# A change to a kernel

A Trainium2 kernel in Tile. Each change is traced through the code before it is run; then its result is given, and at the end why.

## The inputs

From the reference program:

~~~python
D_MODEL = 1024
BATCH = 1
SEQ = 2048
DEPTH = 1
DEC_BATCH = 8
DEC_SEQ = 16
PAST_LEN = 1024
CHUNK = 64
D_SSM = D_MODEL // 2
SSM_CH = 16
SSM_GROUPS = D_SSM // SSM_CH
SSM_STATE = 64
D_ATTN = D_MODEL - D_SSM
HEAD_DIM = 64
N_HEADS = D_ATTN // HEAD_DIM
PAST_CHUNKS = 8
BAND = PAST_CHUNKS + 1
REL_CLIP = 128
N_REL = 2 * REL_CLIP + 1
EPS = 1e-6
NEG_INF = -1e30
DT_MIN = 1e-3
DT_MAX = 1e-1
SPLITS = [D_SSM, 2 * D_SSM, 2 * D_SSM + D_ATTN, 2 * D_SSM + 2 * D_ATTN, 2 * D_SSM + 3 * D_ATTN]
D_IN = 2 * D_SSM + 4 * D_ATTN
kernel_name = "hymba_s5_chunkband_stream_step"
_drawn_inputs = setup_inputs
def setup_inputs(seed: int = 0) -> dict:
    key = jax.random.key(seed)
    ks = jax.random.split(key, 24)
    f32 = jnp.float32
    kv_rows = min(PAST_CHUNKS * CHUNK, PAST_LEN)
    nrm = lambda k, shp: jax.random.normal(k, shp, f32)
    a_im_base = math.pi * jnp.arange(SSM_STATE, dtype=f32)
    return {
        "x_prompt": nrm(ks[0], (BATCH, SEQ, D_MODEL)),
        "x_sample": nrm(ks[1], (DEC_BATCH, DEC_SEQ, D_MODEL)),
        "cache_k": nrm(ks[2], (DEPTH, DEC_BATCH, kv_rows, N_HEADS, HEAD_DIM)),
        "cache_v": nrm(ks[3], (DEPTH, DEC_BATCH, kv_rows, N_HEADS, HEAD_DIM)),
        "state_ssm_re": 0.1 * nrm(ks[4], (DEPTH, DEC_BATCH, SSM_GROUPS, SSM_STATE)),
        "state_ssm_im": 0.1 * nrm(ks[5], (DEPTH, DEC_BATCH, SSM_GROUPS, SSM_STATE)),
        "norm_gain": 1.0 + 0.05 * nrm(ks[6], (DEPTH, D_MODEL)),
        "w_in": nrm(ks[7], (DEPTH, D_MODEL, D_IN)) * D_MODEL ** -0.5,
        "ssm_a_re": -0.5 + 0.01 * nrm(ks[8], (DEPTH, SSM_GROUPS, SSM_STATE)),
        "ssm_a_im": a_im_base + 0.01 * nrm(ks[9], (DEPTH, SSM_GROUPS, SSM_STATE)),
        "ssm_b_re": nrm(ks[10], (DEPTH, SSM_GROUPS, SSM_STATE, SSM_CH)) * (2 * SSM_CH) ** -0.5,
        "ssm_b_im": nrm(ks[11], (DEPTH, SSM_GROUPS, SSM_STATE, SSM_CH)) * (2 * SSM_CH) ** -0.5,
        "ssm_c_re": nrm(ks[12], (DEPTH, SSM_GROUPS, SSM_CH, SSM_STATE)) * SSM_STATE ** -0.5,
        "ssm_c_im": nrm(ks[13], (DEPTH, SSM_GROUPS, SSM_CH, SSM_STATE)) * SSM_STATE ** -0.5,
        "ssm_d": nrm(ks[14], (DEPTH, SSM_GROUPS, SSM_CH)),
        "ssm_log_dt": jax.random.uniform(ks[15], (DEPTH, SSM_GROUPS), f32, math.log(DT_MIN), math.log(DT_MAX)),
        "w_glu": nrm(ks[16], (DEPTH, D_SSM, 2 * D_SSM)) * D_SSM ** -0.5,
        "q_norm_gain": 1.0 + 0.05 * nrm(ks[17], (DEPTH, HEAD_DIM)),
        "k_norm_gain": 1.0 + 0.05 * nrm(ks[18], (DEPTH, HEAD_DIM)),
        "rel_bias": 0.1 * nrm(ks[19], (DEPTH, N_HEADS, N_REL)),
        "w_out": nrm(ks[20], (DEPTH, D_MODEL, D_MODEL)) * D_MODEL ** -0.5,
    }
def setup_inputs(seed=0):
    import zlib
    import numpy as np
    out = dict(_drawn_inputs(seed))
    spreads = {}
    factors = {'ssm_a_re': 3.896,
     'ssm_c_re': 4.059,
     'ssm_c_im': 3.899,
     'q_norm_gain': 8.0,
     'rel_bias': 8.0}
    for name, (base, spread) in spreads.items():
        noise = np.random.default_rng([zlib.crc32(name.encode()), seed]).standard_normal(out[name].shape)
        drawn = base * np.exp(spread * noise) if base else spread * noise
        out[name] = __import__('jax').numpy.asarray(drawn.astype(out[name].dtype))
    for name, factor in factors.items():
        out[name] = (out[name] * factor).astype(out[name].dtype)
    return out
~~~

## The kernel

This version passes the check below. Parts that the changes do not touch are left out, as marked.

~~~python
import math
from contextlib import ExitStack
import concourse.bass as bass
import concourse.tile as tile
from concourse import mybir
F32 = mybir.dt.float32
F32R = mybir.dt.float32r
I32 = mybir.dt.int32
AF = mybir.ActivationFunctionType
OP = mybir.AluOpType
AX = mybir.AxisListType
PSUM = bass.MemoryType.PSUM
DRAM = bass.MemoryType.DRAM
NT = 17
TILES = [16] + list(range(16))
NG, CH, NS = 32, 16, 64
# ... lines 17 to 20 left out
NH, HD = 8, 64
EPS = 1e-6
GB = 4
# ... lines 24 to 26 left out
def fv(ap):
    return ap.bitcast(F32)
def ap_of(t, offset, pat):
    return bass.AP(tensor=t.tensor, offset=t.offset + offset, ap=pat)
class Build:
    def __init__(self, tc, I, O):
        self.tc, self.nc, self.I, self.O = tc, tc.nc, I, O
        self.flags = {}
        self.stacks = []
    def pool(self, st, name, bufs=1, side="left", space=None):
# ... lines 37 to 41 left out
        return st.enter_context(self.tc.tile_pool(**kw))
    def consts(self, st):
        nc, I = self.nc, self.I
# ... lines 45 to 48 left out
        self.u_d = d.tile([NT * 128, 512], F32, name="u_d")
# ... lines 50 to 52 left out
        self.vp_d = d.tile([2048, NH, 2, 64], F32, name="vp_d")
        self.vs_d = d.tile([128, 512], F32, name="vs_d")
        self.ga_d = d.tile([NT * 128, 512], F32, name="ga_d")
        self.gs_d = d.tile([NT * 128, 512], F32, name="gs_d")
        self.mt_d = d.tile([NT, 128, 8, 128], F32, name="mt_d")
# ... lines 58 to 64 left out
        self.nhalf = c.tile([128, 8], F32, name="nhalf")
        nc.vector.memset(self.nhalf, -0.5)
# ... lines 67 to 70 left out
        self.kgrow = c.tile([128, 64], F32, name="kgrow")
# ... lines 72 to 74 left out
        self.ksd = d.tile([128, 4, 128], F32, name="ksd")
        self.qsd = d.tile([128, 4, 128], F32, name="qsd")
    def late_consts(self):
        nc, I = self.nc, self.I
# ... lines 79 to 82 left out
        nc.sync.dma_start(self.kgrow, ap_of(I["k_norm_gain"], 0, [[0, 128], [1, 64]]))
        self.bias_line()
    PASSES = [("u", "k"), ("v", "q"), ("ga", "gs")]
    NAMES = ["u", "gs", "q", "k", "v", "ga"]
    NR = 5
    def open_fg(self, st):
        self.wp = self.pool(st, "w")
        self.hp = self.pool(st, "h", bufs=2)
        self.ev = self.pool(st, "ev", bufs=2)
        I = self.I
        self.chunks = []
        for ps in range(3):
            for gi in range(2):
                c = 512 * self.NAMES.index(self.PASSES[ps][gi])
                self.chunks += [((ps, gi, k), I["w_in"][128 * k:128 * k + 128, c:c + 512], k) for k in range(8)]
        for f in (1, 0):
            self.chunks += [((3, f, k), I["w_glu"][128 * k:128 * k + 128, 512 * f:512 * f + 512], None) for k in range(4)]
        for f in (0, 1):
            self.chunks += [((4, f, k), I["w_out"][128 * k:128 * k + 128, 512 * f:512 * f + 512], None) for k in range(8)]
        self.raws = {}
        self.W = {}
        self.step = 0
# ... lines 105 to 110 stand in the diff
            self.nc.sync.dma_start(raw, self.chunks[n][1])
            self.raws[n] = raw
    def conv_w(self):
        nc = self.nc
        n = self.nconv
        self.nconv += 1
        key, _, k = self.chunks[n]
        raw = self.raws.pop(n)
        hi = self.wp.tile([128, 512], F32R, tag="whi", name="whi", bufs=16)
        lo = self.wp.tile([128, 512], F32R, tag="wlo", name="wlo", bufs=16)
        if k is None:
            nc.scalar.activation(out=hi, in_=raw, func=AF.Copy)
            nc.vector.tensor_sub(lo, raw, fv(hi))
        else:
            gcol = self.gain[:, k:k + 1]
            nc.scalar.activation(out=hi, in_=raw, func=AF.Copy, scale=gcol)
            nc.vector.scalar_tensor_tensor(lo, raw, gcol, fv(hi), op0=OP.mult, op1=OP.subtract)
        self.W[key] = (hi, lo)
        self.load_w(n + self.NR)
    def due(self, start, gap, n):
        self.cq += [start + gap * j for j in range(n)]
    def tick(self):
        self.step += 1
# ... lines 134 to 144 stand in the diff
        mm(z, a, whi, start=first, stop=False)
        mm(z, a, wlo, start=False, stop=False)
        mm(z, b, whi, start=False, stop=last)
    def inproj(self):
        nc, I, tc = self.nc, self.I, self.tc
        wp, hp, ev = self.wp, self.hp, self.ev
# ... lines 151 to 157 stand in the diff
            if i >= len(seq):
                return
            ps, t = seq[i]
            raw = hp.tile([128, 8, 128], F32, tag="xraw", name="xraw", bufs=1)
            w = 8 // parts
            for j in range(parts):
                nc.sync.dma_start(raw[:, w * j:w * j + w], I["xT"][t][:, w * j:w * j + w])
# ... lines 165 to 169 left out
            if ps == 0:
                xt = xp.tile([128, 1024], F32, tag="xtok", name="xtok")
                nc.sync.dma_start(xt, x3[t])
            XR[i] = raw, xt
        def sumsq(i):
            t = seq[i][1]
            xt = XR.pop(i)[1]
            if xt is not None:
                nc.scalar.activation(out=xt, in_=xt, func=AF.Square, accum_out=self.ss[:, t:t + 1])
                r = self.rstd[:, t:t + 1]
                nc.gpsimd.tensor_scalar(r, self.ss[:, t:t + 1], 1.0 / 1024, EPS, op0=OP.mult, op1=OP.add)
                nc.gpsimd.tensor_tensor(out=r, in0=r, in1=self.nhalf[:, 0:1], op=OP.pow)
                nc.gpsimd.tensor_scalar(self.hrstd[:, t:t + 1], r, 0.5, None, op0=OP.mult)
            dma_h(i + 1)
        def split_h(i, parts=1):
            raw = XR[i][0]
            hi = hp.tile([128, 8, 128], F32R, tag="hhi", name="hhi")
            lo = hp.tile([128, 8, 128], F32R, tag="hlo", name="hlo")
            w = 8 // parts
            for j in range(parts):
                c = slice(w * j, w * j + w)
                nc.scalar.activation(out=hi[:, c], in_=raw[:, c], func=AF.Copy)
                nc.vector.tensor_sub(lo[:, c], raw[:, c], fv(hi[:, c]))
                if parts > 1:
# ... lines 194 to 246 stand in the diff
                gcol = (self.kg2 if g == "k" else self.qg2)[:, 0:1]
# ... lines 248 to 263 stand in the diff
            o = ev.tile([128, 512], F32, tag="plain", name="plain")
# ... lines 265 to 272 stand in the diff
        while self.nconv < 16:
            self.conv_w()
            if self.nconv == 8:
                sumsq(0)
            if self.nconv == 10:
                self.late_consts()
        for ps in range(3):
            for ti, t in enumerate(TILES):
                last = ti == NT - 1
                if last:
                    self.due(self.step + 4, 1.25, 16 if ps < 2 else 8)
                for gi in range(2):
                    g = passes[ps][gi]
                    z = self.psm.tile([128, 512], F32, tag="mm", name="z")
                    for k in range(8):
                        self.busy = bool(self.cq)
                        self.mm3(z, hs[0][:, k], hs[1][:, k], W[ps, gi, k], k == 0, k == 7)
                        if gi == 0 and k == 1:
                            if ps == 2 and last:
                                while not self.flags.get("y"):
                                    yield 500
                                self.glu_load(0)
                            else:
                                nxt = conv_h(ps * NT + ti + 1)
                        self.tick()
                        if ps == 2 and last and gi == 1 and k == 3:
                            self.glu_tr(0)
# ... lines 300 to 311 stand in the diff
        k = pool.tile([128, w], F32, tag="ek", name="ek")
        r = pool.tile([128, w], F32, tag="er", name="er")
        p = pool.tile([128, w], F32, tag="ep", name="ep")
        ki = pool.tile([128, w], I32, tag="eki", name="eki")
        l2e = 1.4426950408889634
# ... lines 317 to 319 left out
        ts(k, k, MAGIC, None, op0=OP.subtract)
# ... lines 321 to 329 left out
        stt(out, p, 1.0, fv(ki), op0=OP.add, op1=OP.mult)
    def s5(self):
        nc, I, tc = self.nc, self.I, self.tc
# ... lines 333 to 336 left out
        ps = self.pool(st, "s5ps", side="right", space=PSUM)
# ... lines 338 to 344 left out
        X = cp.tile([128, NG, CH], F32, name="X")
        Xs = cp.tile([128, NG, CH], F32, name="Xs")
        PB = cp.tile([128, 1280], F32, name="PB")
        C1 = PB[:, 0:512].rearrange("p (g h) -> p g h", g=NG)
        C2 = PB[:, 512:1024].rearrange("p (g h) -> p g h", g=NG)
        h0 = PB[:, 1024:1280].rearrange("p (g b) -> p g b", g=NG)
        ArD = cp.tile([128, NG, 9], F32, name="ArD")
        AiD = cp.tile([128, NG, 9], F32, name="AiD")
        ArS = cp.tile([128, NG, 9], F32, name="ArS")
        AiS = cp.tile([128, NG, 9], F32, name="AiS")
        cb = cp.tile([128, NG, 32], F32, name="cb")
        sb = cp.tile([128, NG, 32], F32, name="sb")
        AH0 = cp.tile([128, NG, NB], F32, name="AH0")
        AH0s = cp.tile([128, NG, NB], F32, name="AH0s")
        rho = cp.tile([128, NG], F32, name="rho")
        FINp = cp.tile([128, NG], F32, name="FINp")
# ... lines 361 to 379 left out
        are, aim, ldt = PA[:, 0:32], PA[:, 32:64], PA[:, 64:96]
# ... lines 381 to 387 left out
        tt(lr, dt, are, op=OP.mult)
# ... lines 389 to 401 left out
        ll, a, ra, e, th, tl = tiny("ll"), tiny("a"), tiny("ra"), tiny("e"), tiny("th"), tiny("tl")
# ... lines 403 to 410 left out
        tt(th, a, e, op=OP.add)
        ts(th, th, MAGIC12, MAGIC12, op0=OP.add, op1=OP.subtract)
        tt(tl, a, th, op=OP.subtract)
# ... lines 414 to 417 left out
        for lo, n, base, step in ((0, 9, 0, 1), (9, 16, 8, 8), (25, 16, 0, 128)):
# ... lines 419 to 463 left out
        ts(nr, ArD[:, :, 1], 1.0, None, op0=OP.subtract)
        tt(den, are, are, op=OP.mult)
# ... lines 466 to 469 left out
        tt(fr, nr, are, op=OP.mult)
# ... lines 471 to 473 left out
        tt(fi, A1i, are, op=OP.mult)
        tt(t0, nr, aim, op=OP.mult)
        tt(fi, fi, t0, op=OP.subtract)
# ... lines 477 to 479 left out
        shc = [128, NG, CH]
        T1 = pp.tile(shc, F32, name="T1")
        frb = fr[:, :, None].to_broadcast(shc)
        fib = fi[:, :, None].to_broadcast(shc)
        tt(X, B1, frb, op=OP.mult)
        tt(T1, B2, fib, op=OP.mult)
        tt(X, X, T1, op=OP.add)
# ... lines 487 to 489 left out
        tt(Xs, Xs, T1, op=OP.subtract)
        yield 500
        shb = [128, NG, NB]
        T2 = pp.tile(shb, F32, name="T2")
        a8 = ArD[:, :, 8:9].to_broadcast(shb)
        i8 = AiS[:, :, 8:9].to_broadcast(shb)
# ... lines 496 to 500 left out
        tt(AH0s, AH0s, T2, op=OP.subtract)
        yield 500
        pst.close()
        while not self.flags.get("u"):
            yield None
        mp = self.pool(st, "s5m", side="right", bufs=2)
        Tm = []
        for i in range(2):
            t = cp2 = mp.tile([128, GB, 128], F32, name=f"T{i}", bufs=1)
# ... lines 510 to 516 stand in the diff
            sha = [128, GB, 9, CH]
            ca = mp.tile(sha, F32, tag="CA", name="CA", bufs=3)
            tmp = mp.tile(sha, F32, tag="btmp", name="btmp", bufs=1)
            tt(ca, C1[:, gs, None, :].to_broadcast(sha), ArS[:, gs, :, None].to_broadcast(sha), op=OP.mult)
            tt(tmp, C2[:, gs, None, :].to_broadcast(sha), AiD[:, gs, :, None].to_broadcast(sha), op=OP.mult)
            tt(ca, ca, tmp, op=OP.subtract)
            CA[b] = ca
            shv = [128, GB, 8, CH]
            vb = mp.tile(shv, F32, tag="bt", name="VBp", bufs=1)
            tmp2 = mp.tile(sha, F32, tag="btmp", name="btmp", bufs=1)
            t2 = tmp2[:, :, 0:8]
            tt(vb, X[:, gs, None, :].to_broadcast(shv), ArD[:, gs, 7::-1, None].to_broadcast(shv), op=OP.mult)
            tt(t2, Xs[:, gs, None, :].to_broadcast(shv), AiS[:, gs, 7::-1, None].to_broadcast(shv), op=OP.mult)
            tt(vb, vb, t2, op=OP.add)
            VBp[b] = vb
        def build_b(b):
            gs = slice(b * GB, (b + 1) * GB)
            pv = ps.tile([128, GB, 128], F32, tag="ut", name="pv")
            for g in range(GB):
                nc.tensor.transpose(pv[:, g], VBp[b][:, g].rearrange("p j h -> p (j h)"), self.ident)
            vb = mp.tile([128, GB, 128], F32, tag="VB", name="VB")
            nc.scalar.activation(out=vb, in_=pv, func=AF.Copy)
            VB[b] = vb
        def build_c(b):
            pk = ps.tile([16, GB, 128], F32, tag="ut", name="pk")
# ... lines 542 to 552 stand in the diff
        U, P, UT, HP = {}, {}, {}, {}
        def load_u(b, i):
            c0, n = BLK[i]
            u = mp.tile([128, L, GB * CH], F32, tag="U", name="U", bufs=3)
            nc.sync.dma_start(u[0:n], u4[c0:c0 + n, :, b * GB * CH:(b + 1) * GB * CH])
            U[b, i] = u
        def perm_u(b, i):
            n = BLK[i][1]
            u = U.pop((b, i))
            o = mp.tile([128, GB, L, CH], F32, tag="P", name="P")
            src = u[0:n].rearrange("p j (g h) -> p g j h", g=GB)
            nc.scalar.activation(out=o[0:n], in_=src, func=AF.Copy)
            P[b, i] = o.rearrange("p g j h -> p g (j h)")
        def step_a(b, i):
            c0, n = BLK[i]
            if i == 0:
                UT[b] = mp.tile([128, GB, 272], F32, tag="UT", name="UT")
                HP[b] = mp.tile([128, GB, 273], F32, tag="HP", name="HP")
                nc.vector.memset(HP[b][:, :, 0:1], 0.0)
                nc.vector.tensor_copy(HP[b][:, :, 257:273].rearrange("p g (b k) -> p g b k", k=2)[:, :, :, 0],
                                      h0[:, b * GB:(b + 1) * GB, :])
            p = ps.tile([128, GB, 128], F32, tag="ut", name="ut")
            o = P.pop((b, i))
            for g in range(GB):
                nc.tensor.transpose(p[:, g, 0:n], o[0:n, g], self.ident[0:n, 0:n])
            nc.scalar.activation(out=UT[b][:, :, c0:c0 + n], in_=p[:, :, 0:n], func=AF.Copy)
        def feed(n):
            def blk(m):
                return m // 3, m % 3
            if n + 3 < 3 * NBATCH:
                load_u(*blk(n + 3))
            if n + 1 < 3 * NBATCH:
                perm_u(*blk(n + 1))
            if n < 3 * NBATCH:
                step_a(*blk(n))
        def tables(q):
            sh = [128, 16, 16]
            co = mp.tile(sh, F32, tag="cos", name="cos", bufs=4)
            si = mp.tile(sh, F32, tag="sin", name="sin", bufs=4)
            tmp = mp.tile(sh, F32, tag="ttmp", name="ttmp", bufs=1)
            def bb(x):
                return x[:, q, None, 0:16].to_broadcast(sh)
            def aa(x):
                return x[:, q, 16:32, None].to_broadcast(sh)
            gtt(out=co, in0=aa(cb), in1=bb(cb), op=OP.mult)
            gtt(out=tmp, in0=aa(sb), in1=bb(sb), op=OP.mult)
            gtt(out=co, in0=co, in1=tmp, op=OP.subtract)
            tmp = mp.tile(sh, F32, tag="ttmp", name="ttmp", bufs=1)
            gtt(out=si, in0=aa(sb), in1=bb(cb), op=OP.mult)
            gtt(out=tmp, in0=aa(cb), in1=bb(sb), op=OP.mult)
            gtt(out=si, in0=si, in1=tmp, op=OP.add)
            return co.rearrange("p a b -> p (a b)"), si.rearrange("p a b -> p (a b)")
        VV, TB, GG = {}, {}, {}
# ... lines 606 to 609 left out
        def step_swap(b, g):
            v = VV[b, g]
            vs = mp.tile([128, 272], F32, tag="vs", name="vs")
            nc.scalar.activation(out=vs[0:64], in_=v[64:128], func=AF.Copy)
            nc.scalar.activation(out=vs[64:128], in_=v[0:64], func=AF.Copy)
            VV[b, g] = v, vs
        def step_rot(b, g):
            q = b * GB + g
            v, vs = VV.pop((b, g))
            co, si = TB.pop(q)
            t1 = mp.tile([128, 256], F32, tag="t1", name="t1", bufs=1)
            t2 = mp.tile([128, 256], F32, tag="t2", name="t2", bufs=1)
            G = mp.tile([128, 256], F32, tag="G", name="G")
            tt(t1, co, v[:, 0:256], op=OP.mult)
            hp = HP[b][:, g, 257:273].rearrange("p (b k) -> p b k", k=2)
            v2 = v[:, 256:272].rearrange("p (b k) -> p b k", k=2)
            vs2 = vs[:, 256:272].rearrange("p (b k) -> p b k", k=2)
            x8 = mp.tile([128, NB], F32, tag="x8", name="x8")
            tt(t2, si, vs[:, 0:256], op=OP.mult)
            tt(hp[:, :, 1], v2[:, :, 0], AH0[:, q], op=OP.add)
            tt(t1, t1, t2, op=OP.add)
            stt(FINs[:, :, q], hp[:, :, 1], ArD[:, q, 8:9], v2[:, :, 1], op0=OP.mult, op1=OP.add)
            nc.vector.tensor_tensor_scan(G, rho[:, q:q + 1].to_broadcast([128, 256]), t1, 0.0, op0=OP.mult, op1=OP.add)
# ... lines 633 to 635 left out
        def step_gs(b, g):
            G, co, si = GG[b, g]
            Gs = mp.tile([128, 256], F32, tag="Gs", name="Gs", bufs=1)
            nc.scalar.activation(out=Gs[0:64], in_=G[64:128], func=AF.Copy)
            nc.scalar.activation(out=Gs[64:128], in_=G[0:64], func=AF.Copy)
            GG[b, g] = G, Gs, co, si
        def step_h(b, g):
            q = b * GB + g
            G, Gs, co, si = GG.pop((b, g))
            t3 = mp.tile([128, 256], F32, tag="t1", name="t1", bufs=1)
            t4 = mp.tile([128, 256], F32, tag="t2", name="t2", bufs=1)
            tt(t3, co, G, op=OP.mult)
            tt(t4, si, Gs, op=OP.mult)
            tt(HP[b][:, g, 1:257], t3, t4, op=OP.subtract)
            nc.vector.tensor_copy(FINp[:, q:q + 1], HP[b][:, g, 256:257])
        def step_c(b, i):
            c0, n = BLK[i]
            p = ps.tile([128, GB, 128], F32, tag="y", name="y", bufs=2)
            h0c = c0 if i < 2 else 257
            for g in range(GB):
                nc.tensor.matmul(p[0:n, g], UT[b][:, g, c0:c0 + n], Tm[b % 2][:, g], start=True, stop=False)
                nc.tensor.matmul(p[0:n, g], HP[b][:, g, h0c:h0c + n],
                                 CA[b][:, g, 1:9].rearrange("p j h -> p (j h)"), start=False, stop=True)
# ... lines 659 to 664 stand in the diff
            load_u(0, n)
        build_a(0)
        TB[0] = tables(0)
        TB[1] = tables(1)
        yield 4 * SL
        perm_u(0, 0)
# ... lines 671 to 698 stand in the diff
                        build_b(b + 1)
                        yield SL
# ... lines 701 to 712 stand in the diff
        nc.vector.tensor_copy(of, pf)
        nc.scalar.dma_start(self.O["rp"], of[:, 0:64])
        nc.scalar.dma_start(self.O["ip"], of[:, 64:128])
        for i in range(2):
            pf = ps.tile([128, 128], F32, tag="ut", name="pf2")
            nc.tensor.transpose(pf, FINs[:, 4 * i:4 * i + 4].rearrange("p b g -> p (b g)"), self.ident)
            of = mp.tile([128, 128], F32, tag="bt", name="of2", bufs=1)
            nc.vector.tensor_copy(of, pf)
            nc.scalar.dma_start(self.O["rs"][128 * i:128 * i + 128], of[:, 0:64])
            nc.scalar.dma_start(self.O["is"][128 * i:128 * i + 128], of[:, 64:128])
        yield 300
        self.flags["y"] = True
        st.close()
    def bias_line(self):
        nc, I = self.nc, self.I
# ... lines 728 to 733 left out
        nc.vector.tensor_scalar(rl[:, 0:511], rr[:, 0:1].to_broadcast([NH, 511]), -1.0, None, op0=OP.mult)
# ... lines 735 to 739 left out
    def decode(self):
        nc, I = self.nc, self.I
        st = ExitStack()
        p = self.pool(st, "dec", side="right", bufs=2)
        ps = self.pool(st, "decps", side="right", space=PSUM)
# ... lines 745 to 747 left out
        nc.sync.dma_start(kts, self.ksd)
        qbd = p.tile([128, 4, NB, 32], F32, name="qbd", bufs=1)
        nc.gpsimd.memset(qbd, 0.0)
        for s in range(2):
            r = slice(64 * s, 64 * s + 64)
            nc.sync.dma_start(qbd[r, :, :, 16 * s:16 * s + 16].rearrange("p m b i -> p (m b) i"),
                              self.qsd[r].rearrange("p m (b i) -> p (m b) i", b=NB))
        m0 = p.tile([128, 1], F32, name="m0", bufs=1)
        m1 = p.tile([128, 1], F32, name="m1", bufs=1)
        nc.vector.tensor_reduce(m0, self.ident.rearrange("p (m s i) -> p s m i", m=4, s=2)[:, 0], axis=AX.XY, op=OP.add)
        nc.vector.tensor_scalar(m1, m0, -1.0, 1.0, op0=OP.mult, op1=OP.add)
        KV, SM, PT = {}, {}, {}
# ... lines 760 to 769 stand in the diff
            r0 = 2048 + 16 * b
            nc.sync.dma_start(vn, self.vs_d[16 * b:16 * b + 16, :])
            nc.sync.dma_start(ga, ap_of(self.ga_d, r0 * 512, [[64, NH], [512, 16], [1, 64]]))
            KV[b] = vc, vn, ga
        def qk(b):
            kc = KC.pop(b)
            s = ps.tile([128, 2, 512], F32, tag="s", name="s")
            for m in range(4):
# ... lines 778 to 780 left out
                nc.tensor.matmul(o[:, 0, 0:264], q, kc[:, m, 0:264], start=True, stop=True, tile_position=tp)
                nc.tensor.matmul(o[:, 1, 0:248], q, kc[:, m, 264:512], start=True, stop=True, tile_position=tp)
# ... lines 783 to 786 left out
            nc.vector.tensor_tensor_reduce(out=sn.rearrange("p (a k) -> p a k", a=2), in0=s[:, :, 0:264],
                                           in1=Dn.rearrange("p (a k) -> p a k", a=2), scale=1.0, scalar=3e38,
                                           op0=OP.add, op1=OP.min, accum_out=mn[:, 0:1])
            SM[b] = sn, mn
        def soft(b):
            sn, mn = SM[b]
            pr = p.tile([128, 528], F32, tag="pr", name="pr")
            nc.scalar.activation(out=pr, in_=sn, func=AF.Exp, scale=-1.0, bias=mn[:, 0:1], accum_out=mn[:, 1:2])
# ... lines 795 to 798 left out
        def tr(b):
            pr, mn = SM[b]
            t = ps.tile([128, 8, 128], F32, tag="pt", name="pt")
# ... lines 802 to 805 left out
            nc.scalar.activation(out=o[:, 0:4], in_=t[:, 0:4], func=AF.Copy)
            nc.vector.tensor_copy(o[0:16, 4], t[0:16, 4])
            PT[b] = o
        def pv(b):
            vc, vn, ga = KV.pop(b)
            t = PT.pop(b)
            pr, mn = SM.pop(b)
            o = ps.tile([128, 128], F32, tag="o", name="o")
# ... lines 814 to 846 left out
        t = ps.tile([128, 8, 128], F32, tag="pt", name="pt")
# ... lines 848 to 854 left out
    def attention(self):
        nc, I = self.nc, self.I
        st = ExitStack()
        p = self.pool(st, "att", side="right", bufs=2)
        ps = self.pool(st, "attps", side="right", space=PSUM)
        NP = 8
        sub = nc.gpsimd.tensor_tensor
        KS, Q, VB, BI, GA = {}, {}, {}, {}, {}
        S, PR, PT, SUM, OT, GT = {}, {}, {}, {}, {}, {}
# ... lines 864 to 869 left out
        for m, P in units:
# ... lines 871 to 881 left out
        def load(n):
            m, g, B, u = jobs[n]
            cols = slice(256 * B, 256 * B + 256)
            def rows(src, x):
                return src[x, 128 * m:128 * m + 128, cols].rearrange("(s d) t -> d s t", s=2)
            if (g, m) not in KS:
                KS[g, m] = p.tile([128, 2, width], F32R, tag="ks", name="ks")
# ... lines 889 to 901 left out
        def load_ga(u):
            m, P = u
            ga = p.tile([128, 2, 128], F32, tag="ga", name="ga", bufs=3)
            nc.sync.dma_start(ga, self.ga_d[256 * P:256 * P + 256, 128 * m:128 * m + 128]
                              .rearrange("(t p) e -> p t e", p=128))
            GA[u] = ga
        def span(i):
            return max(0, i - 4), i + 1
        def qk(x):
            m, P, s, a = x
            i = 2 * P + a
# ... lines 913 to 915 left out
            ps_s = ps.tile([128, 2, 512], F32, tag="s", name="s")
            ks = KS[grp[P], m][:, s]
            key = 128 * k0 - 256 * base[grp[P]]
            for bank, (c0, w) in enumerate(parts):
                for j, qq in enumerate(Q[m, P]):
                    nc.tensor.matmul(ps_s[:, bank, 0:w], qq[:, s, 128 * a:128 * a + 128],
                                     ks[:, key + c0:key + c0 + w], start=(j == 0), stop=(j == 1))
# ... lines 923 to 930 left out
            nc.vector.tensor_tensor_reduce(out=o, in0=i0, in1=i1, scale=1.0, scalar=3e38, op0=OP.add, op1=OP.min,
                                           accum_out=mn)
            S[x] = sn, mn, n
        def soft(x):
            m, P, s, a = x
            sn, mn, n = S.pop(x)
            if (m, P) not in SUM:
                SUM[m, P] = p.tile([128, 2, 2], F32, tag="sum", name="sum", bufs=3)
            nc.scalar.activation(out=sn[:, 0:n], in_=sn[:, 0:n], func=AF.Exp, scale=-1.0, bias=mn,
                                 accum_out=SUM[m, P][:, a, s:s + 1])
            PR[x] = sn
        def tr(x):
            m, P, s, a = x
            k0, k1 = span(2 * P + a)
            pr = PR.pop(x)
            t = ps.tile([128, 8, 128], F32, tag="pt", name="pt")
            for k in range(k1 - k0):
                nc.tensor.transpose(t[:, k], pr[:, 128 * k:128 * k + 128], self.ident)
            if a == 0:
                PT[m, P, s] = (p.tile([128, 6, 2, 128], F32R, tag="pth", name="pth"),
                               p.tile([128, 6, 2, 128], F32R, tag="ptl", name="ptl"))
            j = k0 - (2 * P - 4)
# ... lines 953 to 959 stand in the diff
            w0 = 2 * P - 4
            kts = [2 * P] + [k for k in range(max(0, w0), 2 * P + 2) if k != 2 * P]
            hl = PT.pop(x)
            for n, k in enumerate(kts):
                a0, a1 = (0, 1) if k == w0 else ((1, 2) if k == 2 * P + 1 else (0, 2))
                w = VB[grp[P], m, k // 2][:, k % 2, s, :]
                for j, t in enumerate(hl):
                    nc.tensor.matmul(o[:, a0:a1], w, t[:, k - w0, a0:a1, :], start=(n == 0 and j == 0),
                                     stop=(n == len(kts) - 1 and j == 1), skip_group_check=True)
            if s == 0:
                OT[m, P] = p.tile([128, 2, 128], F32, tag="ot", name="ot")
# ... lines 971 to 977 stand in the diff
            nc.vector.reciprocal(out=sm, in_=sm)
            g4 = g.rearrange("p t (s d) -> p t s d", s=2)
            nc.gpsimd.tensor_tensor(out=g4, in0=g4, in1=sm[:, :, :, None].to_broadcast([128, 2, 2, 64]), op=OP.mult)
            GT[u] = g
        def gate_b(u):
            m, P = u
            g = GT.pop(u)
            t = self.pst.tile([128, 2, 128], F32, tag="tr", name="tg")
            for a in range(2):
# ... lines 987 to 998 stand in the diff
            nj += 1
        load_ga(units[0])
        yield 5 * SL
        N = len(subs)
        for i in range(N + 8):
            if i < N:
                x = subs[i]
                ui = i // 4
                m, P = units[ui]
                while not self.flags.get(("ga", 2 * P + 1)):
# ... lines 1009 to 1029 stand in the diff
                if lastu and r in (0, 2) and nb < len(heads):
                    bias(heads[nb])
                    nb += 1
                if r == 1 and ui + 1 < len(units):
                    load_ga(units[ui + 1])
                if ui + 1 < len(units):
                    while nj < need[ui + 1] and need[ui + 1] - nj > 1 - r:
                        load(nj)
                        nj += 1
        self.flags["att"] = True
        st.close()
    def glu_load(self, t):
        if t >= NT:
            return
        y = self.ev.tile([128, 512], F32, tag="zs", name="y")
        self.nc.sync.dma_start(y, self.y_d[128 * t:128 * t + 128])
        self.GY[t] = y
    def glu_tr(self, t):
        nc = self.nc
        y = self.GY.pop(t)
        pt = self.pst.tile([128, 4, 128], F32, tag="tr", name="ty")
        for k in range(4):
            nc.tensor.transpose(pt[:, k], y[:, 128 * k:128 * k + 128], self.ident)
        hi = self.hp.tile([128, 8, 128], F32R, tag="hhi", name="yh")
        lo = self.hp.tile([128, 8, 128], F32R, tag="hlo", name="yl")
        nc.scalar.activation(out=hi[:, 0:4], in_=pt, func=AF.Copy)
        nc.vector.tensor_tensor(out=lo[:, 0:4], in0=pt, in1=fv(hi[:, 0:4]), op=OP.subtract)
        self.GY[t] = hi, lo
    GY = {}
    def glu(self):
        nc = self.nc
        W, Z = self.W, {}
        def out(t):
            ms = Z.pop(t)
            pt = self.pst.tile([128, 4, 128], F32, tag="tr", name="tm")
            for k in range(4):
                nc.tensor.transpose(pt[:, k], ms[:, 128 * k:128 * k + 128], self.ident)
            o = self.ev.tile([128, 4, 128], F32, tag="kt", name="mo", bufs=1)
            nc.scalar.activation(out=o, in_=pt, func=AF.Copy)
            nc.scalar.dma_start(self.mt_d[t, :, 0:4, :], o)
        for t in range(NT):
            if t == 0:
                self.due(self.step + 16, 10, 8)
            if t == NT - 1:
                self.due(self.step + 2, 1.25, 8)
            hi, lo = self.GY.pop(t)
            g = self.ev.tile([128, 512], F32, tag="plain", name="gs")
            nc.sync.dma_start(g, self.gs_d[128 * t:128 * t + 128])
            z = {}
            for f in (1, 0):
# ... lines 1080 to 1092 left out
                if f == 1:
                    th = self.ev.tile([128, 512], F32, tag="sq", name="th", bufs=1)
# ... lines 1095 to 1102 left out
    def outproj(self):
        nc, I, O = self.nc, self.I, self.O
        x3 = I["x"].rearrange("(t p) d -> t p d", p=128)
        M, H = {}, {}
# ... lines 1107 to 1112 left out
        def conv(i):
            m = M.pop(i)
            hi = self.hp.tile([128, 8, 128], F32R, tag="hhi", name="mh")
            lo = self.hp.tile([128, 8, 128], F32R, tag="hlo", name="ml")
# ... lines 1117 to 1125 left out
        for i, t in enumerate(TILES):
# ... lines 1127 to 1133 left out
            hi, lo = H.pop(i)
            for f in range(2):
# ... lines 1136 to 1146 left out
                o = self.ev.tile([128, 512], F32, tag="plain", name="o")
                nc.vector.tensor_tensor(out=o, in0=z, in1=x, op=OP.add)
                dst = O["yp"][128 * t:128 * t + 128, c] if t < 16 else O["ys"][:, c]
# ... lines 1150 to 1197 left out
def layout(inp):
# ... lines 1199 to 1201 left out
    def rows(v):
        return v.reshape(64, -1)
    def dup(top, bot):
        return np.concatenate([top, bot], axis=0)
    are, aim = g["ssm_a_re"][0].T, g["ssm_a_im"][0].T
# ... lines 1207 to 1234 left out
def kernel(**inputs):
# ... lines 1236 to 1239 left out
    arrays, I, O = {}, {}, {}
    for name, a in lay.items():
        arrays[f"in_{name}_dram"] = a
        I[name] = nc.dram_tensor(f"in_{name}_dram", a.shape, mybir.dt.from_np(a.dtype), kind="ExternalInput").ap()
    for i, (name, shape) in enumerate(OUTS.items()):
        O[name] = nc.dram_tensor(f"out_{i}_dram", shape, F32, kind="ExternalOutput").ap()
# ... lines 1246 to 1249 left out
~~~

## The check

Each version is built for the chip and then run in the instruction-level simulator with its race detector on. The run must end, and the outputs must be finite and agree with the reference within bounds. A version can fail by a data race, a semaphore race, a deadlock, NaN or inf, wrong values, a read of memory that it has not written, or a refusal by the build. The simulator fills memory that was never written with NaN and refuses most reads of bytes that still belong to an earlier tile. Tile gives a tile its slot at its first write; tiles of one tag take their slots in the order in which the code first writes them, while other ready work may be reordered; a deadlock over slots is found when the kernel is built. The race detector takes semaphore waits and drains, with what follows from them, as order. Queue order serves between TensorE's matmuls and transposes, except in the row-tile case below; on another engine it does not order a compute instruction's write after an earlier compute instruction's read, whatever the distance. It also counts as data races, when nothing orders them, two engines on one PSUM bank and 32-partition quadrant, reads included; two matmuls from different row tiles of one tiling mode into one bank and quadrant; and two Pool instructions in which different Q7 cores both read or both write the same 16 partitions, the cores being counted from each operand's start partition. A wait on an engine's compute instruction covers its earlier compute instructions. Most reads of SBUF or PSUM bytes last written under another tensor's name are refused, padding included.

## Change 1, to the kernel above

~~~diff
--- before.py
+++ after.py
@@ -105,6 +105,7 @@
         self.cq = []
         self.nconv = 0
         self.later = []
+        self.nd = 0
     def load_w(self, n):
         if n < len(self.chunks):
             raw = self.wp.tile([128, 512], F32, tag="wraw", name="wraw", bufs=self.NR)
@@ -134,11 +135,12 @@
         while self.cq and self.step >= self.cq[0]:
             self.cq.pop(0)
             self.conv_w()
-        if self.step % 2 == 0:
-            for e in self.later:
-                e[0] -= 1
-            while self.later and self.later[0][0] <= 0:
-                self.later.pop(0)[1]()
+        while self.later and self.later[0][0] <= self.step:
+            self.later.pop(0)[2]()
+    def defer(self, n, fn):
+        self.nd += 1
+        self.later.append((self.step + n, self.nd, fn))
+        self.later.sort(key=lambda e: e[:2])
     def mm3(self, z, a, b, w, first, last):
         whi, wlo = w
         mm = self.nc.tensor.matmul
@@ -151,7 +153,7 @@
         xst = ExitStack()
         xp = self.pool(xst, "xt")
         x3 = I["x"].rearrange("(t p) d -> t p d", p=128)
-        passes, W, later = self.PASSES, self.W, self.later
+        passes, W = self.PASSES, self.W
         seq = [(ps, t) for ps in range(3) for t in TILES]
         XR = {}
         def dma_h(i, parts=1):
@@ -194,53 +196,61 @@
                     self.conv_w()
             return hi, lo
         def conv_h(i):
-            hs = split_h(i)
-            sumsq(i)
-            return hs
+            raw = XR[i][0]
+            hi = hp.tile([128, 8, 128], F32R, tag="hhi", name="hhi")
+            lo = hp.tile([128, 8, 128], F32R, tag="hlo", name="hlo")
+            nc.scalar.activation(out=hi, in_=raw, func=AF.Copy)
+            def rest():
+                nc.vector.tensor_sub(lo, raw, fv(hi))
+                sumsq(i)
+            self.defer(2, rest)
+            return hi, lo
         def rows(t):
             return slice(t * 128, (t + 1) * 128)
+        def store(n, dst, src):
+            self.defer(n, lambda: nc.scalar.dma_start(dst, src))
         def ev_plain(g, t, z):
             r = self.rstd[:, t:t + 1]
             if g == "v" and t < 16:
                 w = ev.tile([128, NH, 2, 64], F32R, tag="vhl", name="vhl", bufs=1)
                 z3 = z.rearrange("p (h d) -> p h d", h=NH)
                 nc.scalar.activation(out=w[:, :, 0], in_=z3, func=AF.Copy, scale=r)
-                nc.vector.scalar_tensor_tensor(w[:, :, 1], z3, r, fv(w[:, :, 0]), op0=OP.mult, op1=OP.subtract)
-                nc.scalar.dma_start(self.vp_d[rows(t)], fv(w))
+                self.defer(1, lambda: nc.vector.scalar_tensor_tensor(w[:, :, 1], z3, r, fv(w[:, :, 0]), op0=OP.mult,
+                                                                     op1=OP.subtract))
+                store(4, self.vp_d[rows(t)], fv(w))
                 if t < 12:
                     return
             o = ev.tile([128, 512], F32, tag="plain", name="plain")
             if g == "u":
                 nc.scalar.activation(out=o, in_=z, func=AF.Copy, scale=r)
-                nc.scalar.dma_start(self.u_d[rows(t)], o)
+                store(1, self.u_d[rows(t)], o)
             else:
                 nc.vector.tensor_scalar(o, z, r, None, op0=OP.mult)
                 if t < 16:
-                    nc.scalar.dma_start(self.O["vp"][(t - 12) * 128:(t - 11) * 128], o)
+                    store(4, self.O["vp"][(t - 12) * 128:(t - 11) * 128], o)
                 else:
-                    nc.scalar.dma_start(self.vs_d, o)
-                    nc.scalar.dma_start(self.O["vs"], o)
+                    store(3, self.vs_d, o)
+                    store(3, self.O["vs"], o)
         def ev_norm(g, t, z):
             r = self.rstd[:, t:t + 1]
             zs = ev.tile([128, 512], F32, tag="zs", name="zs")
             sq = ev.tile([128, 512], F32, tag="sq", name="sq", bufs=1)
             s8 = ev.tile([128, 8], F32, tag="s8", name="s8")
+            nc.scalar.activation(out=sq, in_=z, func=AF.Square, scale=r)
             nc.scalar.activation(out=zs, in_=z, func=AF.Copy, scale=r)
-            nc.scalar.activation(out=sq, in_=z, func=AF.Square, scale=r)
-            nc.vector.tensor_reduce(s8, sq.rearrange("p (h d) -> p h d", h=8), axis=AX.X, op=OP.add)
-            nc.gpsimd.tensor_scalar(s8, s8, 1.0 / 64, EPS, op0=OP.mult, op1=OP.add)
-            nc.gpsimd.tensor_tensor(out=s8, in0=s8, in1=self.nhalf, op=OP.pow)
             z3 = zs.rearrange("p (h d) -> p h d", h=8)
-            nc.vector.tensor_mul(z3, z3, s8[:, :, None].to_broadcast([128, 8, 64]))
-            if g == "k" and t >= 12:
-                o = ev.tile([128, 512], F32, tag="plain", name="plain")
-                nc.gpsimd.tensor_tensor(out=o.rearrange("p (h d) -> p h d", h=8), in0=z3,
-                                        in1=self.kgrow[:, None, :].to_broadcast([128, 8, 64]), op=OP.mult)
-                if t < 16:
-                    nc.scalar.dma_start(self.O["kp"][(t - 12) * 128:(t - 11) * 128], o)
-                else:
-                    nc.scalar.dma_start(self.O["ks"], o)
-            def fin():
+            def power():
+                nc.vector.tensor_reduce(s8, sq.rearrange("p (h d) -> p h d", h=8), axis=AX.X, op=OP.add)
+                nc.gpsimd.tensor_scalar(s8, s8, 1.0 / 64, EPS, op0=OP.mult, op1=OP.add)
+                nc.gpsimd.tensor_tensor(out=s8, in0=s8, in1=self.nhalf, op=OP.pow)
+            def scale():
+                nc.vector.tensor_mul(z3, z3, s8[:, :, None].to_broadcast([128, 8, 64]))
+                if g == "k" and t >= 12:
+                    o = ev.tile([128, 512], F32, tag="plain", name="plain")
+                    nc.gpsimd.tensor_tensor(out=o.rearrange("p (h d) -> p h d", h=8), in0=z3,
+                                            in1=self.kgrow[:, None, :].to_broadcast([128, 8, 64]), op=OP.mult)
+                    store(4, self.O["kp"][(t - 12) * 128:(t - 11) * 128] if t < 16 else self.O["ks"], o)
+            def turn():
                 pt = self.pst.tile([128, 4, 128], F32, tag="tr", name="pt")
                 for m in range(4):
                     nc.tensor.transpose(pt[:, m], zs[:, m * 128:(m + 1) * 128], self.ident)
@@ -248,16 +258,19 @@
                 if t == 16:
                     o = ev.tile([128, 4, 128], F32, tag="kt", name="kt", bufs=1)
                     nc.scalar.activation(out=o, in_=pt, func=AF.Copy, scale=gcol)
-                    nc.scalar.dma_start(self.ksd if g == "k" else self.qsd, o)
+                    store(2, self.ksd if g == "k" else self.qsd, o)
                     return
                 hi = ev.tile([128, 4, 128], F32R, tag="kt", name="kth", bufs=1)
                 lo = ev.tile([128, 4, 128], F32R, tag="ktl", name="ktl", bufs=1)
                 nc.scalar.activation(out=hi, in_=pt, func=AF.Copy, scale=gcol)
-                nc.vector.scalar_tensor_tensor(lo, pt, gcol, fv(hi), op0=OP.mult, op1=OP.subtract)
+                self.defer(2, lambda: nc.vector.scalar_tensor_tensor(lo, pt, gcol, fv(hi), op0=OP.mult,
+                                                                     op1=OP.subtract))
                 for x, o in enumerate((hi, lo)):
                     dst = (self.kt_d if g == "k" else self.qt_d)[x].rearrange("(m p) t -> p m t", p=128)
-                    nc.scalar.dma_start(dst[:, :, t * 128:(t + 1) * 128], fv(o))
-            later.append([7, fin])
+                    store(2 + 3 * x, dst[:, :, t * 128:(t + 1) * 128], fv(o))
+            self.defer(2, power)
+            self.defer(7, scale)
+            self.defer(11, turn)
         def ev_silu(g, t, z):
             th = ev.tile([128, 512], F32, tag="zs", name="th")
             xs = ev.tile([128, 512], F32, tag="sq", name="xs", bufs=1)
@@ -265,8 +278,11 @@
             h = self.hrstd[:, t:t + 1]
             nc.scalar.activation(out=th, in_=z, func=AF.Tanh, scale=h)
             nc.vector.tensor_scalar(xs, z, h, None, op0=OP.mult)
-            nc.vector.scalar_tensor_tensor(o, th, 1.0, xs, op0=OP.add, op1=OP.mult)
-            nc.scalar.dma_start((self.ga_d if g == "ga" else self.gs_d)[rows(t)], o)
+            self.defer(1, lambda: nc.vector.scalar_tensor_tensor(o, th, 1.0, xs, op0=OP.add, op1=OP.mult))
+            def put():
+                nc.scalar.dma_start((self.ga_d if g == "ga" else self.gs_d)[rows(t)], o)
+                self.flags[g, t] = True
+            self.defer(4, put)
         EV = {"u": ev_plain, "v": ev_plain, "k": ev_norm, "q": ev_norm, "ga": ev_silu, "gs": ev_silu}
         dma_h(0, 4)
         hs = split_h(0, 4)
@@ -300,12 +316,11 @@
                             self.glu_load(1)
                         yield 650
                     EV[g](g, t, z)
-                    self.flags[g, t] = True
                 hs = nxt
             if ps == 0:
                 xst.close()
-            for g in passes[ps]:
-                self.flags[g] = True
+            if ps == 0:
+                self.defer(2, lambda: self.flags.update(u=True))
     def exp_dve(self, pool, out, x, w):
         nc = self.nc
         ts, stt = nc.vector.tensor_scalar, nc.vector.scalar_tensor_tensor
@@ -510,7 +525,7 @@
             nc.gpsimd.memset(t, 0.0)
             Tm.append(t)
         gtt = nc.gpsimd.tensor_tensor
-        CA, VB, VBp = {}, {}, {}
+        CA, VB, VBp, KR, YS = {}, {}, {}, {}, {}
         NBATCH = NG // GB
         def build_a(b):
             gs = slice(b * GB, (b + 1) * GB)
@@ -542,11 +557,16 @@
             for g in range(GB):
                 nc.tensor.matmul(pk[:, g], X[:, b * GB + g, :], CA[b][:, g, 0:8].rearrange("p j h -> p (j h)"),
                                  start=True, stop=True)
-            kr = mp.tile([16, GB, 128], F32, tag="bt", name="kr", bufs=1)
+            KR[b] = pk
+        def build_d(b):
+            pk = KR[b]
+            kr = KR[b] = mp.tile([16, GB, 128], F32, tag="bt", name="kr", bufs=1)
             nc.vector.tensor_copy(kr, pk)
             nc.vector.tensor_tensor(out=kr[:, :, 0:16], in0=kr[:, :, 0:16], in1=Deye[:, b * GB:(b + 1) * GB], op=OP.add)
+        def build_e(b):
+            kr = KR.pop(b)
             for j in range(8):
-                nc.gpsimd.dma_start(Tm[b % 2][16 * j:16 * j + 16, :, 16 * j:128], kr[:, :, 0:128 - 16 * j])
+                nc.scalar.dma_start(Tm[b % 2][16 * j:16 * j + 16, :, 16 * j:128], kr[:, :, 0:128 - 16 * j])
         u4 = self.u_d.rearrange("(c j) e -> c j e", j=L)
         y4 = self.y_d.rearrange("(c j) e -> c j e", j=L)
         BLK = [(0, 128), (128, 128), (256, 16)]
@@ -659,6 +679,10 @@
             y = mp.tile([128, L, GB * CH], F32, tag="y", name="y")
             nc.scalar.activation(out=y[0:n].rearrange("p j (g h) -> p g j h", g=GB),
                                  in_=p[0:n].rearrange("p g (j h) -> p g j h", j=L), func=AF.Gelu_apprx_tanh)
+            YS[b, i] = y
+        def step_y(b, i):
+            c0, n = BLK[i]
+            y = YS.pop((b, i))
             nc.scalar.dma_start(y4[c0:c0 + n, :, b * GB * CH:(b + 1) * GB * CH], y[0:n])
         SL = self.SL_S5
         for n in range(3):
@@ -671,28 +695,35 @@
         build_b(0)
         yield SL
         for n in range(3):
+            if n == 1:
+                build_d(0)
             feed(n)
-            if n == 1:
+            if n == 0:
                 build_c(0)
+            if n == 2:
+                build_e(0)
             yield SL
         for b in range(NBATCH):
+            nx = b + 1 < NBATCH
             for sl in range(6):
                 if 2 <= sl:
                     step_gs(b, sl - 2)
                 if sl < 4:
                     step_b1(b, sl)
                     step_swap(b, sl)
-                    q = b * GB + sl
-                    if q + 2 < NG:
-                        TB[q + 2] = tables(q + 2)
                 if 1 <= sl < 5:
                     step_rot(b, sl - 1)
+                if b and 1 <= sl < 4:
+                    step_y(b - 1, sl - 1)
+                yield SL
                 if 2 <= sl:
                     step_h(b, sl - 2)
-                yield SL
+                q = b * GB + sl
+                if sl < 4 and q + 2 < NG:
+                    TB[q + 2] = tables(q + 2)
                 if b and sl < 3:
                     step_c(b - 1, sl)
-                if b + 1 < NBATCH:
+                if nx:
                     if sl == 0:
                         build_a(b + 1)
                     if sl == 3:
@@ -701,12 +732,16 @@
                     if sl == 4:
                         build_c(b + 1)
                         yield SL
+                        build_d(b + 1)
                     if sl >= 3:
                         feed(3 * (b + 1) + sl - 3)
+                    if sl == 5:
+                        build_e(b + 1)
                 yield SL
         for i in range(3):
             step_c(NBATCH - 1, i)
             yield 1740
+            step_y(NBATCH - 1, i)
         pf = ps.tile([32, 128], F32, tag="ut", name="pf")
         nc.tensor.transpose(pf, FINp, self.ident)
         of = mp.tile([32, 128], F32, tag="bt", name="of", bufs=1)
@@ -760,10 +795,10 @@
         KC = {}
         def load_k(b):
             if b < NB:
-                KC[b] = p.tile([128, 4, 512], F32, tag="kc", name="kc")
+                KC[b] = p.tile([128, 4, 512], F32, tag="kc", name="kc", bufs=3)
                 nc.sync.dma_start(KC[b], I["kcT"][b])
         def load_v(b):
-            vc = p.tile([128, 4, 512], F32, tag="vc", name="vc")
+            vc = p.tile([128, 4, 512], F32, tag="vc", name="vc", bufs=3)
             vn = p.tile([16, 512], F32, tag="vn", name="vn")
             ga = p.tile([128, 64], F32, tag="ga", name="ga")
             nc.sync.dma_start(vc, I["vc"][b].rearrange("(t p) e -> p t e", p=128))
@@ -953,7 +988,7 @@
             n = k1 - k0
             h, l = (v[:, j:j + n, a, :] for v in PT[m, P, s])
             nc.scalar.activation(out=h, in_=t[:, 0:n], func=AF.Copy)
-            nc.vector.tensor_tensor(out=l, in0=t[:, 0:n], in1=fv(h), op=OP.subtract)
+            post.append(lambda: nc.vector.tensor_tensor(out=l, in0=t[:, 0:n], in1=fv(h), op=OP.subtract))
         def pv(x):
             m, P, s = x
             o = ps.tile([128, 2, 128], F32, tag="o", name="o")
@@ -971,7 +1006,8 @@
             mine, other = ((slice(0, 64), slice(64, 128)), (slice(64, 128), slice(0, 64)))[s]
             tmp = p.tile([128, 2, 128], F32, tag="tmp", name="tmp", bufs=1)
             nc.scalar.activation(out=tmp[mine], in_=o[other], func=AF.Copy)
-            nc.vector.tensor_tensor(out=OT[m, P][mine], in0=o[mine], in1=tmp[mine], op=OP.add)
+            ot = OT[m, P]
+            post.append(lambda: nc.vector.tensor_tensor(out=ot[mine], in0=o[mine], in1=tmp[mine], op=OP.add))
         def gate_a(u):
             sm = SUM.pop(u)
             g = GA.pop(u)
@@ -987,12 +1023,20 @@
                 nc.tensor.transpose(t[:, a], g[:, a], self.ident)
             o = p.tile([128, 2, 128], F32, tag="mo", name="mo")
             nc.vector.tensor_mul(o, OT.pop(u), t)
-            nc.scalar.dma_start(self.mt_d[2 * P:2 * P + 2, :, 4 + m, :].rearrange("t p q -> p t q"), o)
+            def put():
+                nc.scalar.dma_start(self.mt_d[2 * P:2 * P + 2, :, 4 + m, :].rearrange("t p q -> p t q"), o)
+                if m == 3:
+                    self.flags["att", P] = True
+            post.append(put)
         subs = [(m, P, s, a) for m, P in units for s in range(2) for a in range(2)]
         SL = self.SL_ATT
         heads = [2 * m + s for g in range(len(starts)) for m in range(4) for s in range(2)]
         bias(heads[0])
         bias(heads[1])
+        post = []
+        def flush():
+            while post:
+                post.pop(0)()
         nb, nj = 2, 0
         while nj < need[0]:
             load(nj)
@@ -1009,21 +1053,23 @@
                     yield None
                 qk(x)
                 yield SL
+                flush()
                 soft(x)
             if 0 <= i - 1 < N:
                 tr(subs[i - 1])
                 yield SL
+                flush()
             if i >= 2 and i - 2 < N and subs[i - 2][3] == 1:
                 pv(subs[i - 2][:3])
                 yield SL
+                flush()
             if i >= 4 and (i - 4) % 4 == 0 and (i - 4) // 4 < len(units):
                 gate_a(units[(i - 4) // 4])
             if i >= 7 and (i - 7) % 4 == 0 and (i - 7) // 4 < len(units):
                 u = units[(i - 7) // 4]
                 gate_b(u)
-                if u[0] == 3:
-                    self.flags["att", u[1]] = True
                 yield SL // 2
+                flush()
             if i < N:
                 r = i % 4
                 lastu = P == starts[grp[P]] + self.GROUPS[grp[P]] - 1
~~~

### Trace

**Step 1. Hunks, in order.**
- `open_fg`/`tick`: counter `nd`; `later` now holds (step, nd, fn), run when `step` is reached; `defer` added.
- `conv_h`: tag `hhi` written at once; `hlo` and `sumsq` two ticks later.
- `ev_plain`, `ev_norm`, `ev_silu`: second operations and stores deferred; tags `plain`, `zs`, `sq`, `kt`, `ktl`, `vhl`, PSUM `mm` and `tr` live longer; `flags["ga", t]` set in `put`.
- End of pass: only `flags["u"]` is set, deferred.
- `s5`: `build_c` split into c, d, e; `step_y` split from `step_c`; `step_h` and `tables` moved past a yield; Tm DMAs moved from Pool to ACT.
- `decode`: `kc`, `vc` to 3 slots.
- `attention`: `post` list and `flush`; `att` flag moved into `put`.

**Step 2. The tick queue.** `defer` appends `(self.step + n, self.nd, fn)` and sorts on `e[:2]`, so two functions are never compared. `tick` pops an entry before calling it; `turn`, which itself defers, appends entries due later and the loop re-reads `later[0]`. There are 8 ticks per gi and 16 per tile. An entry with n=1, made after k=7's tick, runs after the next group's k=0 `mm3`.

**Step 3. conv_h.** At gi=0, k=1, step s, `hi` is written; at s+2 `rest` writes `lo`, then `sumsq(i)` pops XR and calls `dma_h(i+1)`. Does `xraw` (1 slot) get overwritten early? Both readers of `raw` are traced before `dma_h(i+1)`. First trip: the prologue's `sumsq(0)` has made XR[1], and `conv_h(1)` reads it. Middle, i=16: `xt` is used at ti=15, before `xst.close()`. At i=17 ps is 1, so `xt` is None. Last, i=50: `dma_h(51)` returns. `lo` has about twelve ticks before `hs = nxt` hands it to a matmul, and `rstd` for the tile is ready before its EV.

**Step 4. ev_norm slots.** Let EV run at s: `zs` and `sq` written; power s+2, scale s+7, turn s+11, `hi` store s+13, `lo` written s+13 and stored s+16. The next norm EV is s+16 and its turn s+27, so the single `kt` and `ktl` slots are free. Within step s+13 the `lo` operation carries a lower nd than the store and runs first. `zs` has two slots: q's tile 15 holds one until s+11; ga's first takes the other at s+8 and is read at s+9; gs's arrives at s+16. The queue empties in time.

**Step 5. plain.** Pass 0, t≥12: k writes at s+7, u at s+8, u stores at s+9, k at s+11. Two are live, with two slots, and the third comes at s+23. Pass 1: v stores by +4. At the pass boundary, k's tile 15 and v's tile 16 are the two. Silu first writes at +1 and stores at +4, while EVs are 8 apart. `vhl` has one slot, is stored at +4, and is rewritten at +16. These orders hold.

**Step 6. PSUM z.** The `vhl` low half reads z3 at +1, after k=0 of the next z has been traced. Would one slot for `mm` deadlock? It would, since the new write would precede the old read. The line opening `psm` is left out. From printed tiles, attention's `s` and `pt` take two banks each and `o` one, so five of eight; `tr` needs one, which leaves room for two `mm` slots. With two, the third z begins eight ticks later, after the read. Residual doubt on an unseen line. `tr` is read again at turn+2; no other `tr` tile begins there: `glu_tr(0)` comes at the end of pass 2, and `gate_b` follows ga flags.

**Step 7. Flags.** `("ga", t)` is now set after the store is traced, so a waiting qk cannot see it before the DMA. The `u` stores are at +1, eight steps before the pass ends, and the flag comes at +2 after that. Removed: `flags[g]` for other g and `flags[g, t]` for g other than ga and gs. The printed waits name only "u", "y" and ("ga", …). The driver and lines 1107 to 1133 are left out; whether one of them waits on a removed name cannot be settled.

**Step 8. s5 `ut`.** The `s5ps` pool opens with no bufs, so `ut` may have one slot. Does another `ut` tile begin between `build_c` and `build_d`? Prologue: n=0 does feed(0), then build_c(0); n=1 does build_d(0) before feed(1). Main, sl=4: build_c, yield, build_d, then feed. None intervenes.
`bt` (1 slot): VBp in build_a, read by build_b, kr in build_d, read by build_e at sl=5 (n=2 in the prologue); the next build_a is at sl=0 of the next batch. Free each time.

**Step 9. Tm.** `nc.scalar.dma_start(Tm[b % 2][16 * j:...` at sl=5 of batch b fills parity b+1. The last readers of that parity, `step_c(b-1, …)`, ran at sl 0 to 2. The first reader of the new contents comes a batch later. ACT-queue DMA from SBUF to SBUF without cast is legal. The eight targets are disjoint partitions.

**Step 10. tables, G, y.** At sl the live cos tiles before `tables(q+2)` are q-1 (in GG), q and q+1, since `step_h(sl-2)` has popped q-2. The new one is the fourth of four. G: sl-2 and sl-1, two of two. Gs (1 slot) is read by step_h before the next gs. `t1`/`t2` alternate rot and h, each finished before the next. TB: q+2 is set at sl 0 to 3, so the next batch's first two exist. `step_c(b-1, 0..2)` at sl 0..2 is matched by `step_y` at sl 1..3; the tail pairs them too. `HP[b+1]` starts at sl=3, after `step_c(b-1, 2)`.

**Step 11. Attention post.** `tr` appends the `l` write and flushes after its yield; pv(i-2) comes later in that trip, so both halves of `ptl` are written before its matmuls. pv's add is flushed before `gate_b` at i=4u+7 (last pv at 4u+5). The lambdas capture per-call locals, and `ot` is held although `OT` is popped. The last `gate_b` is flushed, so every `put` and `att` flag is issued before `st.close()`.

**Step 12. decode space.** `kc` and `vc` are 8 KiB per slot, so 16 KiB more. The printed left-side pools come to roughly 112 KiB and dec to some 75; the whole total cannot be formed, and the visible part stays below 208.

**Step 13. Weighing.** No printed line yields a fault. The riskiest access is the deferred read of `pk` in the shared `ut` slot, closed by `build_d` standing before `feed` in both places. Next is z's delayed read, which rests on the unseen `mm` slot count, then the removed flags. The forecast is that the version passes.

Verdict before the run: it passes the check (chance of passing: 82 in 100).

### Result

The version passed the check.

## Why change 1 passed

A near version deadlocked:

~~~text
DeadlockException: Deadlock detected!
Tile cos_4673 (needed by I-4676, InstTensorTensor from kernel.py::617) is waiting for a slot of tag 'cos' (without tag= or offset=, a tile's tag is its name) of pool 's5m' (bufs=4); all of that tag's slots are held by cos_4214, cos_4456, cos_4525, cos_4589.
Tile wraw_4765 (needed by I-4766, InstDMACopy from kernel.py::112) is waiting for a slot of tag 'wraw' (without tag= or offset=, a tile's tag is its name) of pool 'w' (bufs=5); all of that tag's slots are held by wraw_1984, wraw_1993, wraw_4734, wraw_4746, wraw_4755.
If the tiles on a line above must be live at the same time, raise bufs= for their tag or give some of them another tag.
[cut]
~~~

From that version to this one:

~~~diff
--- before.py
+++ after.py
@@ -712,7 +712,4 @@
                     step_b1(b, sl)
                     step_swap(b, sl)
-                    q = b * GB + sl
-                    if q + 2 < NG:
-                        TB[q + 2] = tables(q + 2)
                 if 1 <= sl < 5:
                     step_rot(b, sl - 1)
@@ -722,4 +719,7 @@
                 if 2 <= sl:
                     step_h(b, sl - 2)
+                q = b * GB + sl
+                if sl < 4 and q + 2 < NG:
+                    TB[q + 2] = tables(q + 2)
                 if b and sl < 3:
                     step_c(b - 1, sl)
~~~

The easiest place to break is tag `cos`, `bufs=4`. At `sl` of 2 or 3, `tables(q + 2)` needs a slot while the tables of q-1, q and q+1 still have readers to come. That makes four, provided q-2 is finished. Here `step_h(b, sl - 2)` pops and last reads q-2's `co` and `si` first, and only then comes `TB[q + 2] = tables(q + 2)`.

The near version traced `tables` before `yield SL` and `step_h` after it. The new table was then a fifth, ahead of the oldest one's last reader, with other generators' work traced between. The message shows this: `cos_4673` waits while `cos_4214`, `cos_4456`, `cos_4525` and `cos_4589` hold all four slots. The wide gap after `cos_4214` likely makes the request the one at `sl` 3 and `cos_4214` q-2.

The message, which is cut off, does not show whether `wraw_4765` is part of the cycle. Likely Pool work queued behind the blocked table write held up what `step_h` had to follow.

The kernel before the change also called `tables` before `step_h`, but in one slice, with only `step_rot` between and no `yield`. `tables` runs on GpSimd and `step_h`'s reads on VectorE, so `step_h` could likely still run first. The deciding rule, from the message, is that a tag's slots must cover the tiles that must be live at the same time; a tile whose last reader can still run before the new tile's first write does not count.

On a chip. No chip run of this version is shown, and a pass in the simulator leaves that open.

The trace in hindsight. The forecast was right. Step 10 decided it: it counted q-1, q and q+1, and closed the fourth slot on `step_h` having popped q-2. The near run confirms that this order matters.

Step 7 is false in "eight steps before the pass ends": the u evacuation runs eight steps before the end and its store comes at +1, so seven.

Step 6's claim that one `mm` slot would deadlock was not tested: tracing the new write before the old read does not alone force it, since the new write is on TensorE and the old read on VectorE. Step 6 also rested on the unseen line that opens `psm`, step 7 on the left-out driver and lines in `outproj`, and step 12 on an incomplete space sum. The pass settles that the delayed read of z, the removed flags and the third `kc` and `vc` slots neither deadlock nor run out of space.

To carry over. When a change moves a tile's last reader past a `yield`, recount the tag's live tiles at the next allocation and see that the allocation is traced after the read that frees its slot.
